# A change to a kernel

A Trainium2 kernel in raw Bass. Each change is traced through the code before it is run; then its result is given, and at the end why.

## The inputs

From the reference program:

~~~python
D_MODEL = 1024
BATCH = 1
SEQ = 256
DEPTH = 2
CHUNK = 64
N_A_LAYERS = DEPTH // 2
N_B_LAYERS = DEPTH - N_A_LAYERS
GMLP_BLOCK = 128
GMLP_WIDTH = D_MODEL
GMLP_GROUPS = 8
GMLP_GROUP_DIM = GMLP_WIDTH // GMLP_GROUPS
N_HEADS = 16
HEAD_DIM = D_MODEL // N_HEADS
LEFT_CHUNKS = 8
BAND = (LEFT_CHUNKS + 1) * CHUNK
PAD = LEFT_CHUNKS * CHUNK
REL_CLIP = 128
REL_SIZE = 2 * REL_CLIP + 1
D_FF = ((8 * D_MODEL // 3 + 127) // 128) * 128
CONV_WIDTH = 3
EPS = 1e-6
NEG_INF = -1e30
HEAD_DIM_2 = 64
N_HEADS_2 = D_MODEL // HEAD_DIM_2
FOX_HEADS = N_HEADS_2 // 2
SWA_HEADS = N_HEADS_2 - FOX_HEADS
SWA_KV_HEADS = max(1, SWA_HEADS // 4)
SWA_WINDOW = 128
Q_BLOCK = 128
DSA_HEADS = N_HEADS_2
DSA_KV_HEADS = max(1, DSA_HEADS // 4)
IDX_HEADS = 8
IDX_DIM = 64
DSA_TOPK_MAX = 256
D_FF_2 = 2816
N_EXPERTS = 8
TOP_K = 2
D_FF_EXPERT = 1408
ROPE_THETA = 10000.0
NORM_EPS = 1e-6
N_EVEN = (DEPTH + 1) // 2
N_ODD = DEPTH // 2
EVEN_IN = sum(EVEN_SPLITS)
ODD_IN = sum(ODD_SPLITS)
def setup_inputs(seed=0):
    out = dict(first_inputs(seed))
    for name, value in second_inputs(seed + 1).items():
        if name != "x":
            out[name + "_2"] = value
    return out
def setup_inputs(seed=0):
    import zlib
    import numpy as np
    out = dict(_drawn_inputs(seed))
    spreads = {}
    factors = {'a_v_norm_g': 3.639,
     'a_b_s': 3.695,
     'kv_norm_g': 4.077,
     'b_norm_g': 8.0,
     'f_conv_b': 3.828,
     'e_norm_mix_2': 3.711,
     'e_sinks_2': 6.449,
     'o_norm_mix_2': 3.004,
     'o_router_b_2': 20.397,
     'o_norm_ffn_2': 3.457}
    for name, (base, spread) in spreads.items():
        noise = np.random.default_rng([zlib.crc32(name.encode()), seed]).standard_normal(out[name].shape)
        drawn = base * np.exp(spread * noise) if base else spread * noise
        out[name] = __import__('jax').numpy.asarray(drawn.astype(out[name].dtype))
    for name, factor in factors.items():
        out[name] = (out[name] * factor).astype(out[name].dtype)
    return out
~~~

## The kernel

This version passes the check below. Parts that the changes do not touch are left out, as marked.

~~~python
from contextlib import ExitStack
import concourse.bass as bass
from concourse import mybir
F32 = mybir.dt.float32
F32R = mybir.dt.float32r
I32 = mybir.dt.int32
U32 = mybir.dt.uint32
ALU = mybir.AluOpType
ACT = mybir.ActivationFunctionType
AXX = mybir.AxisListType.X
P = 128
D = 1024
S = 256
NT = S // P
KT = D // P
DH = 64
NH = D // DH
FF = 2816
FK = FF // P
FE = 1408
NE = 8
W = 512
# ... lines 23 to 25 left out
AHEAD = 2
EXP = 18
EPS = 1e-6
NEG = -1e30
GONE = -3e38
E_IN = 2312
O_IN = 2120
E_ORDER = (3, 4, 0, 1, 2)
G_ORDER = (2, 3, 0, 1)
O_ORDER = (3, 4, 0, 1, 2)
# ... lines 36 to 50 left out
C_GA, C_GKV, C_GB, C_GF0, C_GF1, C_GEM, C_GEF, C_GOM, C_GOF = (KT * n for n in range(9))
C_CW = 9 * KT
C_CB = C_CW + 2 * 3 * 2 * FK
C_BS = C_CB + 2 * 2 * FK
C_AB = C_BS + KT
C_C = C_AB + 2 * 6 * KT
C_END = C_C + KT
# ... lines 58 to 61 left out
def slots_of(kt, w):
    if kt * w <= SLOT:
        return [kt]
    return ([kt % 4] if kt % 4 else []) + [4] * (kt // 4)
ADA = 24
class Plan:
    def __init__(self):
        self.width, self.kind, self.q, self.at, self.qat, self.ada = [], [], [], {}, {}, []
        self.nq = 0
        left = [ADA, ADA]
        def add(widths, layer=None, first=0):
            for i, w in enumerate(widths):
# ... lines 74 to 77 left out
                if layer is not None and i >= first and i % 2 and left[layer]:
# ... lines 79 to 83 left out
                    self.ada.append((len(self.kind) - 1, layer, n))
        def begin(name):
            self.at[name], self.qat[name] = len(self.kind), self.nq
        def proj(name, n, order=None, kt=KT, layer=None, first=0):
            begin(name)
# ... lines 89 to 97 stand in the diff
        proj("attn_out", D, layer=0)
        proj("up1", 2 * FF)
        proj("down1", D, kt=FK, layer=0)
        assert not left[0]
# ... lines 102 to 120 left out
    def up(self, name, k=1):
        self.n[name] = self.n.get(name, 0) + k
        return self(name)
# ... lines 124 to 134 left out
def build_program(nc, x_in, cols_in, rows_in, vg_in, fg1_in, fg_in, pos_in, ws_in, toep_in, rw_in, stream_in, out):
    PL = Plan()
    AT, QAT = PL.at, PL.qat
    ctx = ExitStack()
    with ctx:
# ... lines 140 to 142 left out
        def sem(name):
            if name not in sems:
                sems[name] = ctx.enter_context(nc.semaphore(name))
            return sems[name]
        h = sb("h", [P, NT, D])
        tok = sb("tok", [P, 3 * NT * D])
        xhi = sb("xhi", [P, KT, S], F32R)
        xlo = sb("xlo", [P, KT, S], F32R)
# ... lines 151 to 154 left out
        ident = sb("ident", [P, P])
        ones = sb("ones", [P, P])
# ... lines 157 to 159 left out
        cols = sb("cols", [P, C_END])
# ... lines 161 to 166 left out
        acc = sb("acc", [P, W])
        st = sb("st", [P, 64])
# ... lines 169 to 171 left out
        ps = ctx.enter_context(nc.psum_tensor("ps", [P, 8, 512], F32))
# ... lines 173 to 184 left out
        with nc.sbuf_tensor("ahi", [P, FK, S], F32R) as ahi, nc.sbuf_tensor("alo", [P, FK, S], F32R) as alo:
# ... lines 186 to 188 left out
        TA, TB, TC = (tok[:, n * NT * D:(n + 1) * NT * D].rearrange("p (t d) -> p t d", t=NT) for n in range(3))
        te = tok[:, 0:NT * E_W].rearrange("p (t d) -> p t d", t=NT)
        to = tok[:, 0:NT * O_IN].rearrange("p (t d) -> p t d", t=NT)
        xT_c = tok[:, 2 * NT * D:3 * NT * D].rearrange("p (k s) -> p k s", k=KT)
        ab = tok[:, 2048:3072].rearrange("p (t c) -> p t c", t=NT)
# ... lines 194 to 199 left out
        SM_C, PT_C = (sm_0, sm_1, two_of(tok[:, 0:768])), (two_of(tok[:, 1024:1792]), two_of(tok[:, 2048:2816]))
# ... lines 201 to 211 left out
        ws = lf[:, 0:1024].rearrange("p (g j) -> p g j", g=KT)
        wsT = lf[:, 1024:2048].rearrange("p (g i) -> p g i", g=KT)
        vg = lf[:, 2048:3072]
        xT_b = lf[:, 0:2048].rearrange("p (k s) -> p k s", k=KT)
# ... lines 216 to 242 left out
        CHUNKED = [head(half(qT, hh, hh // 2), half(kT, hh, hh // 2), TC[:, :, hh * DH:(hh + 1) * DH],
                        lambda t, hh=hh: bias[:, hh, S - (t + 1) * P:S], hh) for hh in range(NH)]
        EVEN = ([head(fqT[:, hh], fkT[:, hh], te[:, :, E_FV + hh * DH:E_FV + (hh + 1) * DH],
# ... lines 246 to 250 left out
        for units, bufs in ((CHUNKED, SM_C), (EVEN, SM_E), (ODD, SM_O)):
# ... lines 252 to 260 left out
        def _(sp):
            sp.dma_start(h[:, :, :], x_in.rearrange("o (t p) d -> p (o t) d", p=P)).then_inc(sem("x_landed"), 16)
            sp.dma_start(cols[:, :], cols_in).then_inc(sem("cols_landed"), 16)
            def load(s, i=None, src=None):
# ... lines 265 to 267 left out
                src = s if src is None else src
                at = stream_in[src, :, 0:w] if i is None else stream_in[bass.ds(i * EXP + src, 1), :, 0:w].rearrange("o p n -> p (o n)")
# ... lines 270 to 292 left out
            sp.dma_start(TC[:, 0, :], fg_in.to_broadcast([P, D])).then_inc(sem("fg_landed"), 16)
            for t in range(NT):
                sp.wait_ge(sem("y_ready"), t + 1)
                sp.dma_start(out[0, t * P:(t + 1) * P, :], TA[:, t, :]).then_inc(sem("stored"), 16)
            sp.wait_ge(sem("stored"), 16 * NT)
        @block.gpsimd
        def _(g):
            g.memset(ident[:, :], 0.0).then_inc(sem("pool"), 1)
            g.memset(ones[:, :], 1.0).then_inc(sem("pool"), 1)
# ... lines 302 to 315 left out
            g.wait_ge(sem("h_added"), 4)
            g.dma_start(bias, toep_in).then_inc(sem("toep_landed"), 16)
            g.wait_ge(sem("toep_landed"), 16)
            g.memset(bias[0:DH, :, P + DH:S], NEG).then_inc(sem("bias_ready"), 1)
        @block.tensor
        def _(pe):
# ... lines 322 to 329 left out
            def product(width, kt, xh, xl, tiles=NT, i=None, at_slot=None, early=False, mid=None, after=None):
                pr_ = chunk_n[0] % 2
                chunk_n[0] += 1
                if T.n.get("acc", 0) > 1:
                    pe.wait_ge(sem("acc_free"), T("acc", 1))
                k0 = 0
                parts = slots_of(kt, width)
                for j, n in enumerate(parts):
# ... lines 338 to 344 left out
                    for t in range(NT):
                        for k in range(n):
                            kk = k0 + k
                            last = mm3(ps[:, 2 * pr_ + t, 0:width], xh[:, kk, t * P:(t + 1) * P], xl[:, kk, t * P:(t + 1) * P],
# ... lines 349 to 369 stand in the diff
                        late()
                    while 2 * made[0] < k:
# ... lines 372 to 378 stand in the diff
                    if t and wait:
                        wait()
                    for k in range(4):
                        last = pe.transpose(trb(k // 2)[:, k % 2, t * P:(t + 1) * P], src[:, t, k * P:(k + 1) * P], ident[:, :])
                        if t and k % 2:
                            last.then_inc(sem("tr"), 1)
                            T.up("tr")
                for r in range(2):
                    pe.wait_ge(sem("tr_free"), T("tr", 1))
                    for t in range(NT):
                        for k in range(2):
                            kk = 4 + 2 * r + k
                            last = pe.transpose(trb(r)[:, k, t * P:(t + 1) * P], src[:, t, kk * P:(kk + 1) * P], ident[:, :])
                    last.then_inc(sem("tr"), 1)
                    T.up("tr")
            def rounds(srcs, first=0):
                for r in range(0, len(srcs), 2):
                    n = first + r // 2
                    if T.n.get("tr", 0) - (n > 0) > 0:
                        pe.wait_ge(sem("tr_free"), T("tr", 1 if n else 0))
                    for k in range(r, min(r + 2, len(srcs))):
                        for t in range(NT):
                            src = srcs[k](t)
                            last = pe.transpose(trb(n % 2)[0:src.shape[1], k - r, t * P:(t + 1) * P], src, ident[:, :])
                    last.then_inc(sem("tr"), 1)
                    T.up("tr")
            def norm_tail(src):
                pe.wait_ge(sem("xn"), T.up("xn"))
                tail(src, lambda: pe.wait_ge(sem("xn"), T.up("xn")))
            def x_ready():
                pe.wait_ge(sem("x_ready"), T.up("x_ready", 2))
                late_x[0] = True
            def transposes(n, i=None):
                pe.wait_ge(sem("tok_ready"), T.up("tok_ready"))
                pe.wait_ge(sem("tr_free"), T("tr"))
                for f in range(n):
                    for t in range(NT):
                        last = pe.transpose(ps[:, 6 + f // 2, (f % 2) * S + t * P:(f % 2) * S + (t + 1) * P],
# ... lines 417 to 430 stand in the diff
                    return
                if turned[0]:
                    pe.wait_ge(sem("ada_taken"), turned[0])
# ... lines 434 to 438 left out
            def broadcast_gates():
                pe.wait_ge(sem("gwide"), T.up("gwide"))
                pe.wait_ge(sem("acc_free"), T("acc"))
# ... lines 442 to 448 stand in the diff
                cols_made = turned_before(name)
                if cols_made:
                    pe.wait_ge(sem("ada_taken"), cols_made)
# ... lines 452 to 469 left out
                def values(p):
                    g = p // 2
                    if p % 2 == 0 and g >= 2:
                        pe.wait_ge(sem("att_o"), bg + g - 1)
                    pe.wait_ge(sem("att_c0"), b + p + 1)
                    pe.wait_ge(sem("att_c1"), b + p + 1)
                    for kk in range(NT):
                        for e in range(2):
                            o = ps[e * DH:(e + 1) * DH, 2 * (1 - sc) + g % 2, p % 2 * S + kk * P:(p % 2 + 1) * S]
                            m = pe.matmul(o, units[2 * p + e]["v"][:, kk, :], pT[p % 2][:, e, kk * S:kk * P + S],
                                          start=kk == 0, stop=kk == NT - 1)
                    m.then_inc(sem("att_pv"), 1)
# ... lines 482 to 490 left out
                def groups(j, k):
                    if j == 0:
                        pe.wait_ge(sem("att_o"), bg + 2)
# ... lines 494 to 531 stand in the diff
            proj(W, after=lambda j: two(TB, 2 + j))
            pe.wait_ge(sem("acc_free"), T("acc", 1))
            two(TA, 0)
            two(TA, 1)
            pe.wait_ge(sem("acc_free"), T("acc"))
# ... lines 537 to 545 stand in the diff
            pe.wait_ge(sem("gates_ready"), 1)
            width = [w for _, w in chunks_of(E_IN, E_ORDER)]
            te_of = lambda c, w=P: (lambda t: te[:, t, c:c + w])
            proj(width[0])
# ... lines 550 to 563 left out
            def fox_heads(j):
                if j == 0:
                    pe.wait_ge(sem("fox_ready"), 1)
                    pe.wait_ge(sem("acc_free"), T("acc"))
# ... lines 568 to 573 left out
            pe.wait_ge(sem("acc_free"), T("acc"))
# ... lines 575 to 582 left out
            width = [w for _, w in chunks_of(O_IN, O_ORDER)]
# ... lines 584 to 590 left out
            pe.wait_ge(sem("acc_free"), T("acc"))
            for u in range(16):
# ... lines 593 to 596 left out
                pe.matmul(ps[:, 2 + u % 4, 0:(t + 1) * P], iqT[r0:r0 + DH, ih // 2, t * P:(t + 1) * P],
                          ikT[r0:r0 + DH, 0:(t + 1) * P], start=True, stop=True).then_inc(sem("ix_psum"), 1)
# ... lines 599 to 605 left out
            pe.wait_ge(sem("acc_free"), T("acc"))
# ... lines 607 to 610 left out
            pe.wait_ge(sem("acc_free"), T("acc"))
# ... lines 612 to 660 left out
                    m.then_inc(sem("w_used"), 1)
# ... lines 662 to 681 left out
                    m.then_inc(sem("w_used"), 1)
# ... lines 683 to 703 left out
            pe.sem_inc(sem("w_used"), AHEAD)
# ... lines 705 to 732 left out
        def _(act):
            T = Tally()
            act.dma_start(ws, ws_in.rearrange("o g i j -> i (o g) j")).then_inc(sem("ws_landed"), 16)
            act.dma_start(gates[:, 0, :], fg1_in.to_broadcast([P, D])).then_inc(sem("fg1_landed"), 16)
            act.dma_start(vg, vg_in.to_broadcast([P, D])).then_inc(sem("consts_landed"), 16)
# ... lines 738 to 743 left out
            def split(n, i=None, per=0):
                while pos[0] < min(n, top[0]):
                    q = pos[0]
                    pos[0] += 1
                    s = PL.s_of[q]
                    w = PL.width[s]
                    act.wait_ge(sem(f"landed{s % RAW}"), 16 * (s // RAW + 1) if i is None else i * (16 * (EXP // RAW)) + 16 * (s // RAW + 1))
# ... lines 751 to 769 stand in the diff
                    if scale is None:
                        act.activation(dst[:, 2 * r:2 * r + 2, :], trb(r % 2), ACT.Copy).then_inc(sem("tr_free"), 1)
                        continue
                    for j in range(2):
                        k = 2 * r + j
                        kw = {} if shift is None else dict(bias=shift[:, k:k + 1])
                        m = act.activation(dst[:, k, :], trb(r % 2)[:, j, :], ACT.Identity, scale=scale[:, k:k + 1], **kw)
                    m.then_inc(sem("tr_free"), 1)
            def copies(dsts, scale=1.0, first=0):
                for r, d in enumerate(dsts, first):
                    act.wait_ge(sem("tr"), T.up("tr"))
                    src = trb(r % 2)[0:d.shape[0], 0:d.shape[1], :]
                    act.activation(d, src, ACT.Copy, scale=scale).then_inc(sem("tr_free"), 1)
            chunk_n = [0]
            def next_pair(w=W):
                chunk_n[0] += 1
                return pair((chunk_n[0] - 1) % 2, w)
            def chunk(slots=2):
# ... lines 788 to 793 stand in the diff
                if heads:
                    src = src.rearrange("p t (h d) -> p t h d", h=heads)
                act.activation(dst, src, func, scale=scale).then_inc(sem("acc_free"), 1)
            def residual(kt=KT):
                for _ in range(2):
                    used[0] += len(slots_of(kt, W))
# ... lines 800 to 805 stand in the diff
                cb = C_CB + layer * 2 * FK
                def evac(first=False):
# ... lines 808 to 814 stand in the diff
                    for f in range(4):
                        c = (f % 2) + (f // 2) * FK + 2 * j
                        sc, bi = cols[:, cw + 4 * FK + c:cw + 4 * FK + c + 1], cols[:, cb + c:cb + c + 1]
                        m = act.activation(conv[:, f, :], ps[:, 6 + f // 2, (f % 2) * S:(f % 2 + 1) * S], ACT.Identity,
                                           scale=sc, bias=bi)
# ... lines 820 to 823 left out
                evac(first=True)
                for j in range(n - 1):
                    evac()
# ... lines 827 to 833 stand in the diff
                    act.wait_ge(sem("sg_used"), T("sg_used"))
                act.activation(sg[:, :, 0:m], next_pair(2 * m)[:, :, m:2 * m], ACT.Silu).then_inc(sem("silu"), 1)
                T.up("sg_used")
            def gated_ffn():
                n = FK // 2
                for j in range(n):
                    evac_gated(256)
                residual(FK)
                T.up("tr", n)
            def attention(units, pT):
# ... lines 844 to 856 left out
                def copy(p):
# ... lines 858 to 860 left out
                    act.activation(pT[p % 2][:, 1, :], ps[:, 7, 0:3 * P], ACT.Copy).then_inc(sem("att_c1"), 1)
                def hi(g):
                    act.wait_ge(sem("att_pv"), b + 2 * g + 2)
                    act.activation(xhi[:, 2 * g:2 * g + 2, :], ps[:, 2 * (1 - sc) + g % 2, :].rearrange("p (k s) -> p k s", k=2),
                                   ACT.Copy).then_inc(sem("att_oh"), 1)
# ... lines 866 to 873 left out
                split(used[0] + SPL)
                hi(3)
                T.up("att", n)
# ... lines 877 to 893 stand in the diff
                    act.wait_ge(sem("angle"), 1)
                    for table, k in ((sinT, 1), (cosT, 3)):
# ... lines 896 to 926 stand in the diff
                act.activation(gates[:, :, :].rearrange("p m (n c) -> p (m n) c", c=W), ps[:, 0:4, :], ACT.Copy)\
                    .then_inc(sem("gates_ready"), 1)
            act.wait_ge(sem("h_normed"), NT)
            stats(h, False)
# ... lines 931 to 936 left out
            act.activation(lgf[:, 1], lgf[:, 2], ACT.Exp, scale=-1.0).then_inc(sem("lgf_act"), 1)
# ... lines 938 to 960 left out
            for n, (c, w) in enumerate(chunks_of(O_IN, O_ORDER)):
                take(to[:, :, c:c + w], w=w)
                if n == 1:
                    act.wait_ge(sem("rope_done"), 2)
                    act.activation(ikd[:, :, 0, :], to[:, :, 2048:2112], ACT.Copy)
                    act.activation(ikd[:, :, 1, :], to[:, :, 2048:2112], ACT.Copy).then_inc(sem("kd_ready"), 1)
# ... lines 967 to 989 left out
            def take_gathered(between=lambda: None):
                for b in range(2):
# ... lines 992 to 994 left out
                    for k in range(4):
                        kk = 4 * b + k
                        m = act.activation(xg[:, kk, :], ps[:, 5 + 2 * b, k * P:(k + 1) * P], ACT.Identity,
                                           scale=scl2[:, 1, 1, kk:kk + 1], bias=shf2[:, 1, 1, kk:kk + 1])
# ... lines 999 to 1003 left out
                act.wait_ge(sem("w_used"), i * EXP + used[0])
# ... lines 1005 to 1018 left out
                act.wait_ge(sem("w_used"), i * EXP + used[0])
# ... lines 1020 to 1064 left out
        def _(dve):
# ... lines 1066 to 1068 left out
            def link(ins):
                ins.then_inc(sem("dve"), 1)
                dve.wait_ge(sem("dve"), T.up("dve"))
            top = [QAT["end"]]
            seen = [0]
            def split(n, i=None, per=0):
                while pos[0] < min(n, top[0]):
                    q = pos[0]
                    pos[0] += 1
                    s = PL.s_of[q]
                    w = PL.width[s]
                    dve.wait_ge(sem("hi_done"), q + 1 if i is None else i * per + (q + 1))
                    dve.tensor_tensor(wlo[:, q % SPL, 0:w], raw[:, s % RAW, 0:w], whi[:, q % SPL, 0:w].bitcast(F32),
                                      ALU.subtract).then_inc(sem("lo_done"), 1)
                    if s + 1 < len(PL.kind) and PL.kind[s + 1] == "a":
                        modulate(s + 1)
            def modulate(s):
                _, layer, n = PL.ada[seen[0]]
# ... lines 1087 to 1113 left out
            def ada_cols(g):
                layer, c = divmod(g, ADA // 2)
# ... lines 1116 to 1118 left out
                dst = (shf2, scl2, gcol)[kind][:, layer, part, half:half + 4]
                m = dve.tensor_tensor(dst, ps[:, 4, 0:4], cols[:, b0:b0 + 4], ALU.add)
                if kind == 1:
                    link(m)
                    g0 = (C_GEM, C_GEF, C_GOM, C_GOF)[2 * layer + part] + half
                    m = dve.scalar_tensor_tensor(dst, dst, 1.0, cols[:, g0:g0 + 4], ALU.add, ALU.mult)
                m.then_inc(sem("ada_taken"), 1)
            def chunk(wait=True, slots=2):
                used[0] += slots
# ... lines 1128 to 1147 stand in the diff
                    x = src[:, 2 * r:2 * r + 2, :]
                    link(dve.tensor_copy(xhi[:, 2 * r:2 * r + 2, :], x))
                    dve.tensor_tensor(xlo[:, 2 * r:2 * r + 2, :], x, xhi[:, 2 * r:2 * r + 2, :].bitcast(F32), ALU.subtract)\
                        .then_inc(sem("x_ready"), 1)
            chunk_n = [0]
            def next_pair():
                chunk_n[0] += 1
                return (chunk_n[0] - 1) % 2
            def skip(n, slots=2):
                for _ in range(n):
                    chunk(wait=False, slots=slots)
                    next_pair()
            def add_h(pr_, n, t, gate=None):
                hs = h[:, t, n * W:(n + 1) * W]
                if gate is None:
                    return dve.tensor_tensor(hs, ps[:, 2 * pr_ + t, :], hs, ALU.add)
# ... lines 1164 to 1170 stand in the diff
                for t in range(NT):
                    m = add_h(pr_, 0, t, gate)
# ... lines 1173 to 1178 stand in the diff
                        dve.wait_ge(sem("t0_done"), T.up("t0_done"))
                    else:
                        dve.wait_ge(sem("w_used"), used[0])
                    add_h(pr_, 1, t, gate).then_inc(sem("h_added"), 1)
# ... lines 1183 to 1188 stand in the diff
                def convolve(j):
                    dve.wait_ge(sem("conv_a"), T.up("conv_a"))
                    for tap, d in ((1, 1), (0, 2)):
                        for f in range(4):
                            c = cw + tap * 2 * FK + (f % 2) + (f // 2) * FK + 2 * j
                            o = conv[:, f, d:S]
                            src = ps[:, 6 + f // 2, (f % 2) * S:(f % 2 + 1) * S - d]
# ... lines 1196 to 1212 left out
                def evac():
                    chunk(wait=False)
                    next_pair()
                    dve.wait_ge(sem("tok_ready"), T.up("tok_ready"))
                    dve.sem_inc(sem("acc_free"), 1)
                    T.up("acc")
                evac()
                for j in range(n - 1):
                    evac()
# ... lines 1222 to 1228 stand in the diff
                hi, lo = ahi[:, 2 * j:2 * j + f, :], alo[:, 2 * j:2 * j + f, :]
                link(dve.tensor_copy(hi, src))
                dve.tensor_tensor(lo, src, hi.bitcast(F32), ALU.subtract).then_inc(sem("a_ready"), 1)
                dve.wait_ge(sem("a_ready"), T.up("a_ready"))
                dve.sem_inc(sem("tr_free"), 1)
            def multiply(m, first=False):
                chunk(wait=False)
# ... lines 1236 to 1239 left out
                dve.tensor_tensor(ab[:, :, 0:m], pair(pr_, m), sg[:, :, 0:m], ALU.mult).then_inc(sem("tok_ready"), 1)
                dve.wait_ge(sem("tok_ready"), T.up("tok_ready"))
                dve.sem_inc(sem("acc_free"), 1)
                dve.sem_inc(sem("sg_used"), 1)
                T.up("acc")
            def gated_ffn(gate):
                n = FK // 2
                multiply(256, first=True)
                for j in range(n - 1):
                    multiply(256)
                    turn_in(j, 2)
                split(used[0] + SPL)
                turn_in(n - 1, 2)
                residual(gate, kt=FK)
            def widen_gates(layer):
                take_cols((layer + 1) * (ADA // 2))
                dve.wait_ge(sem("ada_taken"), (layer + 1) * (ADA // 2))
                g = gcol[:, layer, :, :].rearrange("p m k -> p (m k)").unsqueeze(2).to_broadcast([P, 2 * KT, P])
                dve.tensor_copy(gwide, g).then_inc(sem("gwide"), 1)
            def attention(units, name, sm, pT):
# ... lines 1260 to 1263 left out
                def mask(p):
# ... lines 1265 to 1267 left out
                    for u in (2 * p, 2 * p + 1):
                        first = st[:, 8 + u:9 + u] if units is EVEN and u >= 8 else -GONE
                        for t in range(NT):
                            m = dve.tensor_tensor_reduce(units[u]["sm"][:, parts(t)], ps[:, (4 if p % 2 else 2 * sc) + u % 2, parts(t)],
                                                         units[u]["mask"](t), -1.0, first, ALU.add, ALU.min, neg_max(u, t))
# ... lines 1273 to 1283 left out
                def copy(p):
# ... lines 1285 to 1287 left out
                    dve.tensor_copy(pT[p % 2][:, 0, :], ps[:, 6, 0:3 * P]).then_inc(sem("att_c0"), 1)
# ... lines 1289 to 1306 left out
            def rope(v, heads, t, rt=rt):
# ... lines 1308 to 1312 left out
                dve.tensor_tensor(r[0], x1, cb, ALU.mult)
                dve.tensor_tensor(r[1], x2, sb_, ALU.mult)
                dve.tensor_tensor(r[2], x2, cb, ALU.mult)
                link(dve.tensor_tensor(r[3], x1, sb_, ALU.mult))
# ... lines 1317 to 1327 stand in the diff
            NF = DH // 2
            link(dve.tensor_copy(st[:, 24:26], posi[:, :]))
            for t in range(NT):
                m = dve.tensor_scalar(rot[:, 0, t * NF:(t + 1) * NF], rows[:, R_IF:R_IF + NF], st[:, 24 + t:25 + t], None, ALU.mult)
            link(m)
            for k, quarter in ((1, 0.0), (3, 0.25)):
# ... lines 1334 to 1336 left out
                link(dve.scalar_tensor_tensor(rot[:, k, :], rot[:, 2, :], -TWO_PI_B, rot[:, k, :], ALU.mult, ALU.add))
                link(dve.scalar_tensor_tensor(rot[:, k, :], rot[:, 2, :], -TWO_PI_C, rot[:, k, :], ALU.mult, ALU.add))
                link(dve.tensor_scalar(rot[:, k, :], rot[:, k, :], quarter * 2 * PI, 3.1415925, ALU.add, ALU.min))
                m = dve.tensor_scalar(rot[:, k, :], rot[:, k, :], -3.1415925, None, ALU.max)
# ... lines 1341 to 1379 stand in the diff
            widen_gates(0)
            tail(xT_c)
            skip(2)
            T.up("acc", 2)
            dve.wait_ge(sem("acc_free"), T("acc"))
# ... lines 1385 to 1389 left out
            dve.tensor_scalar(lgf[:, 2], lgf[:, 1], 1.0, None, ALU.add).then_inc(sem("lgf"), 1)
# ... lines 1391 to 1404 left out
            dve.tensor_scalar(of_head(E_FK, DH + 1), cum, -1.0, None, ALU.mult).then_inc(sem("fox_ready"), 1)
# ... lines 1406 to 1419 left out
            dve.wait_ge(sem("acc_free"), T("acc"))
# ... lines 1421 to 1425 left out
            def rotate(first, heads):
                dve.wait_ge(sem("acc_free"), T.up("acc"))
# ... lines 1428 to 1452 left out
            for n in range(TOPK // 8):
                src = score if n == 0 else left
# ... lines 1455 to 1531 left out
            def product(j, i):
                m = 256 if j < 5 else P
                used[0] += 2
                split(used[0] + AHEAD, i, EXP)
                dve.wait_ge(sem("x_silu"), T.up("x_silu"))
                dve.tensor_tensor(abx[:, j % 2, 0:m], ps[:, (2, 0, 1)[j % 3], 0:m], sgx[:, 0:m], ALU.mult).then_inc(sem("x_tok"), 1)
# ... lines 1538 to 1615 left out
                dve.tensor_tensor(h[:, t, :], macc[:, t, :], h[:, t, :], ALU.add).then_inc(sem("h_added"), 1)
# ... lines 1617 to 1628 left out
    def proj(w, order=None):
        kt = w.shape[0] // P
        blocks = w.reshape(kt, P, -1)
        for c, n in chunks_of(w.shape[1], order):
            k0 = 0
            for m in slots_of(kt, n):
                put(blocks[k0:k0 + m, :, c:c + n])
                k0 += m
    def side_by_side(up, gate, width=256):
# ... lines 1638 to 1662 left out
    for s, layer, n in pl.ada:
# ... lines 1664 to 1675 left out
    cols = np.concatenate([by_feature(v) for v in (
        a["a_norm_g"], a["kv_norm_g"], a["b_norm_g"], a["f_norm_g"][0], a["f_norm_g"][1],
        a["e_norm_mix_2"], a["e_norm_ffn_2"], a["o_norm_mix_2"], a["o_norm_ffn_2"],
        a["f_conv_w"], a["f_conv_b"], a["a_b_s"], a["e_ada_b_2"], a["o_ada_b_2"], a["c_2"])], axis=1)
# ... lines 1680 to 1695 left out
~~~

## The check

Each version is built for the chip and then run in the instruction-level simulator with its race detector on. The run must end, and the outputs must be finite and agree with the reference within bounds. A version can fail by a data race, a semaphore race, a deadlock, NaN or inf, wrong values, a read of memory that it has not written, or a refusal by the build. The simulator fills memory that was never written with NaN and refuses most reads of bytes that still belong to an earlier tile.

## Change 1, to the kernel above

~~~diff
--- before.py
+++ after.py
@@ -89,9 +89,9 @@
             add([k * w for _, w in chunks_of(n, order) for k in slots_of(kt, w)], layer, first)
         def expert():
             add([SLOT] * 10 + [SLOT // 2] * 2 + [SLOT] * 5 + [SLOT // 2])
-        proj("gmlp_in", 2 * D, G_ORDER, layer=0, first=4)
+        proj("gmlp_in", 2 * D, G_ORDER)
         proj("gmlp_out", D, layer=0)
-        proj("up0", 2 * FF)
+        proj("up0", 2 * FF, layer=0, first=18)
         proj("down0", D, kt=FK, layer=0)
         proj("kv", 2 * D, layer=0)
         proj("q", D, layer=0)
@@ -349,21 +349,21 @@
                                        wh[:, k, :], wl[:, k, :], kk == 0, kk == kt - 1)
                         if early and j == len(parts) - 1 and t == 0:
                             last.then_inc(sem("t0_done"), 1)
-                        if mid is not None and j == 0 and t == 0:
-                            mid()
+                        if mid is not None and t == 0:
+                            mid(j)
                     last.then_inc(sem("w_used"), 1)
                     ada_turn(PL.s_of[q] + 1)
                     if after is not None:
                         after(j)
                     k0 += n
                 T.up("acc")
-            def proj(width, early=False, after=None):
+            def proj(width, early=False, mid=None, after=None):
                 def second_half(j, k):
                     if k > 4 and late_x[0]:
                         pe.wait_ge(sem("x_ready"), T.up("x_ready", 2))
                         late_x[0] = False
-                product(width, KT, xhi, xlo, at_slot=second_half, early=early, after=after)
-            def down(kt, late):
+                product(width, KT, xhi, xlo, at_slot=second_half, early=early, mid=mid, after=after)
+            def down(kt, late, after=None):
                 made = [0]
                 def hidden_ready(j, k):
                     if j == 2:
@@ -372,7 +372,7 @@
                         made[0] += 1
                         pe.wait_ge(sem("a_ready"), T.up("a_ready"))
                 product(W, kt, ahi, alo, at_slot=hidden_ready)
-                product(W, kt, ahi, alo, early=True)
+                product(W, kt, ahi, alo, early=True, after=after)
             def tail(src, wait=None):
                 pe.wait_ge(sem("tr_free"), T("tr"))
                 for t in range(NT):
@@ -417,14 +417,30 @@
                                             ab[:, t, f * P:(f + 1) * P], ident[:, :])
                 last.then_inc(sem("tr"), 1)
                 T.up("tr")
-            def gated_ffn(n_tr):
+            block_of = lambda src, k: (lambda t: src[:, t, k * P:(k + 1) * P])
+            two = lambda src, r: rounds([block_of(src, 2 * r), block_of(src, 2 * r + 1)], first=r)
+            def lead(slots):
+                def after(j):
+                    if j == slots - 2:
+                        pe.wait_ge(sem("acc_free"), T("acc"))
+                        two(h, 0)
+                        two(h, 1)
+                return after
+            def rest(n):
+                def mid(j):
+                    if j == 0:
+                        pe.wait_ge(sem("h_added"), NT * n)
+                        two(h, 2)
+                        two(h, 3)
+                return mid
+            def gated_ffn(n_tr, mid=None, after=None):
                 n = FK // 2
                 x_ready()
                 for j in range(n):
-                    proj(W)
+                    proj(W, mid=None if j else mid)
                     if j:
                         transposes(n_tr)
-                down(FK, lambda: transposes(n_tr))
+                down(FK, lambda: transposes(n_tr), after)
             turned = [0]
             def ada_turn(s):
                 if (s, turned[0] // (ADA // 2), 2 * (turned[0] % (ADA // 2)) + 1) not in PL.ada:
@@ -442,7 +458,7 @@
                 for m_ in range(2 * KT):
                     m = pe.matmul(ps[:, m_ // 4, m_ % 4 * P:(m_ % 4 + 1) * P], gwide[:, m_, :], ident[:, :], start=True, stop=True)
                 m.then_inc(sem("gates_psum"), 1)
-            def attention(units, name, sm, pT):
+            def attention(units, name, sm, pT, after=None):
                 n = len(units) // 2
                 b, bg = T.n.get("att", 0), T.n.get("att", 0) // 2
                 sc = chunk_n[0] % 2
@@ -494,38 +510,43 @@
                         pe.wait_ge(sem("att_m"), 2 * (b + n))
                     else:
                         pe.wait_ge(sem("att_o"), bg + 4)
-                product(W, KT, xhi, xlo, at_slot=groups, mid=lambda: values(n - 1))
-                product(W, KT, xhi, xlo, early=True)
+                product(W, KT, xhi, xlo, at_slot=groups, mid=lambda j: None if j else values(n - 1))
+                product(W, KT, xhi, xlo, early=True, after=after)
             pe.wait_ge(sem("consts"), 1)
+            pe.wait_ge(sem("x_landed"), 16)
+            tail(h)
+            x_ready()
+            proj(W)
             pe.wait_ge(sem("ws_landed"), 16)
             for g in range(KT):
-                m = pe.transpose(ps[:, g // 4, (g % 4) * P:(g % 4 + 1) * P], ws[:, g, :], ident[:, :])
+                m = pe.transpose(ps[:, 4 + g // 4, (g % 4) * P:(g % 4 + 1) * P], ws[:, g, :], ident[:, :])
             m.then_inc(sem("wsT_psum"), 1)
-            norm_tail(TA)
+            proj(W)
+            proj(W)
+            def spatial(j):
+                if j == 0:
+                    pe.wait_ge(sem("vn_ready"), NT)
+                    pe.wait_ge(sem("wsT_ready"), 2)
+                    pe.wait_ge(sem("acc_free"), 3)
+                    for g in range(KT):
+                        pe.matmul(ps[:, (0, 1, 4, 5)[g // 2], (g % 2) * S:(g % 2 + 1) * S].rearrange("p (t c) -> p t c", t=NT),
+                                  wsT[:, g, :], TB[:, :, g * P:(g + 1) * P], start=True, stop=True).then_inc(sem("spatial"), 1)
+            def gated(r, at):
+                def mid(j):
+                    if j == at:
+                        pe.wait_ge(sem("gz_ready"), 2 * r + 4)
+                        two(TA, r)
+                        two(TA, r + 1)
+                return mid
+            proj(W, mid=gated(0, 1), after=spatial)
             x_ready()
-            pe.wait_ge(sem("wsT_ready"), 1)
-            for c in range(4):
-                proj(W)
-            pe.wait_ge(sem("vn_ready"), NT)
-            pe.wait_ge(sem("wsT_ready"), 2)
-            pe.wait_ge(sem("acc_free"), 4)
-            for g in range(KT):
-                pe.matmul(ps[:, g // 2, (g % 2) * S:(g % 2 + 1) * S].rearrange("p (t c) -> p t c", t=NT),
-                          wsT[:, g, :], TB[:, :, g * P:(g + 1) * P], start=True, stop=True).then_inc(sem("spatial"), 1)
-            pe.wait_ge(sem("gz_ready"), KT)
-            tail(TA)
+            proj(W, mid=gated(2, 0))
+            proj(W, early=True, after=lead(2))
+            gated_ffn(4, rest(1), lead(6))
             x_ready()
-            for c in range(2):
-                proj(W, early=c)
-            norm_tail(TA)
-            gated_ffn(4)
-            norm_tail(TA)
-            x_ready()
-            block_of = lambda src, k: (lambda t: src[:, t, k * P:(k + 1) * P])
-            two = lambda src, r: rounds([block_of(src, 2 * r), block_of(src, 2 * r + 1)], first=r)
-            proj(W, after=lambda j: two(TA, 0) if j == 1 else None)
-            proj(W, after=lambda j: two(TA, 1 + j))
-            proj(W, after=lambda j: two(TA, 3) if j == 0 else None)
+            proj(W, mid=rest(2), after=lambda j: two(h, 0) if j == 1 else None)
+            proj(W, after=lambda j: two(h, 1 + j))
+            proj(W, after=lambda j: two(h, 3) if j == 0 else None)
             proj(W)
             x_ready()
             proj(W, after=lambda j: two(TB, j))
@@ -537,9 +558,8 @@
             two(TA, 2)
             two(TA, 3)
             pe.wait_ge(sem("tr_free"), T("tr"))
-            attention(CHUNKED, "attn_out", SM_C, PT_C)
-            norm_tail(TA)
-            gated_ffn(4)
+            attention(CHUNKED, "attn_out", SM_C, PT_C, lead(2))
+            gated_ffn(4, rest(3))
             norm_tail(TA)
             broadcast_gates()
             x_ready()
@@ -751,19 +771,19 @@
                     if q >= SPL:
                         act.wait_ge(sem("w_used"), q - SPL + 1 if i is None else i * per + (q - SPL + 1))
                     act.activation(whi[:, q % SPL, 0:w], raw[:, s % RAW, 0:w], ACT.Copy).then_inc(sem("hi_done"), 1)
-            def stats(src, added=True):
-                act.activation(st[:, 26:27], ones[:, 0:1], ACT.Sqrt)
+            def squares(src, added=True):
                 for t in range(NT):
                     if added:
                         act.wait_ge(sem("h_added"), T.up("h_added"))
-                    if t:
-                        act.wait_ge(sem("sq"), T("sq"))
-                    T.up("sq")
-                    act.activation(ps[:, 6:8, :], src[:, t, :].rearrange("p (a b) -> p a b", a=2),
-                                   ACT.Square, accum_out=st[:, t:t + 1]).then_inc(sem("sq"), 1)
+                    act.activation(TA[:, t, :], src[:, t, :], ACT.Square, accum_out=st[:, t:t + 1]).then_inc(sem("sq"), 1)
+            def roots():
                 for t in range(NT):
                     act.wait_ge(sem("ms"), T.up("ms"))
                     act.activation(st[:, 4 + t:5 + t], st[:, 2 + t:3 + t], ACT.Sqrt).then_inc(sem("rms"), 1)
+            def stats(src, added=True):
+                act.activation(st[:, 26:27], ones[:, 0:1], ACT.Sqrt)
+                squares(src, added)
+                roots()
             def tail(dst, scale=None, shift=None, rounds=range(4)):
                 for r in rounds:
                     act.wait_ge(sem("tr"), T.up("tr"))
@@ -788,6 +808,13 @@
                 used[0] += slots
                 split(used[0] + AHEAD)
                 act.wait_ge(sem("w_used"), used[0])
+            def by_tile(dst, src, func):
+                for t in range(NT):
+                    m = act.activation(dst[:, t], src[:, t], func, scale=st[:, 6 + t:7 + t])
+                return m
+            def take_scaled(dst, func=ACT.Copy):
+                chunk()
+                by_tile(dst, next_pair(), func).then_inc(sem("acc_free"), 1)
             def take(dst, func=ACT.Copy, w=W, scale=1.0, heads=None):
                 chunk(len(slots_of(KT, w)))
                 src = next_pair(w)
@@ -800,6 +827,21 @@
                     split(used[0] + AHEAD)
                     next_pair()
                 T.up("acc", 2)
+            def residual_then(gain, kt=KT):
+                used[0] += len(slots_of(kt, W))
+                split(used[0] + AHEAD)
+                next_pair()
+                used[0] += len(slots_of(kt, W))
+                split(used[0] + 1)
+                next_pair()
+                tail(xT_c, gain, rounds=(0, 1))
+                split(used[0] + 2)
+                T.up("acc", 2)
+                squares(h)
+                tail(xT_c, gain, rounds=(2, 3))
+                act.activation(st[:, 26:27], ones[:, 0:1], ACT.Sqrt)
+                roots()
+                act.wait_ge(sem("rinv"), T.up("rinv", NT))
             def conv_ffn(layer):
                 n = FK // 2
                 cw = C_CW + layer * 3 * 2 * FK
@@ -808,7 +850,7 @@
                     chunk()
                     if not first:
                         act.wait_ge(sem("tr"), T("tr", -1))
-                    act.activation(ab, next_pair(), ACT.Copy).then_inc(sem("tok_ready"), 1)
+                    by_tile(ab, next_pair(), ACT.Copy).then_inc(sem("tok_ready"), 1)
                 def convolve(j):
                     act.wait_ge(sem("tr"), T.up("tr"))
                     act.wait_ge(sem("conv_used"), T("conv_used"))
@@ -827,7 +869,6 @@
                     convolve(j)
                 split(used[0] + SPL)
                 convolve(n - 1)
-                residual(FK)
             def evac_gated(m):
                 chunk()
                 if T.n.get("sg_used", 0):
@@ -877,17 +918,22 @@
             T.up("conv_used")
             act.wait_ge(sem("consts"), 1)
             act.wait_ge(sem("x_landed"), 16)
+            act.wait_ge(sem("cols_landed"), 16)
+            tail(xT_c, cols[:, C_GA:C_GA + KT], rounds=(0, 1))
+            split(2)
+            tail(xT_c, cols[:, C_GA:C_GA + KT], rounds=(2, 3))
             stats(h, False)
-            split(2)
-            act.wait_ge(sem("wsT_psum"), 1)
-            act.activation(wsT.rearrange("p (b g) i -> p b (g i)", b=2), ps[:, 0:2, :], ACT.Copy).then_inc(sem("wsT_ready"), 1)
-            act.wait_ge(sem("cols_landed"), 16)
-            tail(xT_c, cols[:, C_GA:C_GA + KT])
+            act.wait_ge(sem("rinv"), T.up("rinv", NT))
             for n in range(4):
                 dst = (TB if n < 2 else TA)[:, :, (n % 2) * W:(n % 2 + 1) * W]
-                take(dst, ACT.Gelu_apprx_tanh)
+                if n == 3:
+                    split(used[0] + 2 + AHEAD)
+                    tail(xT_c, rounds=(0, 1))
+                take_scaled(dst, ACT.Gelu_apprx_tanh)
                 T.up("acc")
                 if n == 0:
+                    act.wait_ge(sem("wsT_psum"), 1)
+                    act.activation(wsT.rearrange("p (b g) i -> p b (g i)", b=2), ps[:, 4:6, :], ACT.Copy).then_inc(sem("wsT_ready"), 1)
                     act.activation(cs[:, :], cols[:, C_C:C_C + KT], ACT.Silu).then_inc(sem("cs"), 1)
                 if n == 1:
                     act.wait_ge(sem("consts_landed"), 16 * 4)
@@ -896,31 +942,27 @@
                         act.activation(table[:, :, :].rearrange("p t f -> p (t f)"), rot[:, k, :], ACT.Sin).then_inc(sem("tables"), 1)
                     act.wait_ge(sem("acc_free"), 2)
                     stats(TB, False)
-            tail(xT_c)
-            residual()
-            stats(h)
-            tail(xT_c, cols[:, C_GF0:C_GF0 + KT])
+            tail(xT_c, rounds=(2, 3))
+            residual_then(cols[:, C_GF0:C_GF0 + KT])
             conv_ffn(0)
-            stats(h)
-            tail(xT_c, cols[:, C_GKV:C_GKV + KT])
-            take(TB[:, :, 0:W])
+            residual_then(cols[:, C_GKV:C_GKV + KT], FK)
+            take_scaled(TB[:, :, 0:W])
             tail(xT_b, cols[:, C_GB:C_GB + KT], rounds=(0, 1))
-            take(TB[:, :, W:D])
+            take_scaled(TB[:, :, W:D])
             tail(xT_b, cols[:, C_GB:C_GB + KT], rounds=(2, 3))
-            take(TC[:, :, 0:W])
-            take(TC[:, :, W:D])
+            take_scaled(TC[:, :, 0:W])
+            take_scaled(TC[:, :, W:D])
             split(used[0] + AHEAD + 1)
             copies([kT[:, 2 * r:2 * r + 2, :] for r in range(2)])
-            take(TA[:, :, 0:W])
+            take_scaled(TA[:, :, 0:W])
             split(used[0] + AHEAD + 1)
             copies([kT[:, 2 * r:2 * r + 2, :] for r in range(2, 4)], first=2)
-            take(TA[:, :, W:D])
+            take_scaled(TA[:, :, W:D])
             copies([qT[:, 2 * r:2 * r + 2, :] for r in range(4)], scale=DH ** -0.5)
             attention(CHUNKED, PT_C)
-            residual()
-            stats(h)
-            tail(xT_c, cols[:, C_GF1:C_GF1 + KT])
+            residual_then(cols[:, C_GF1:C_GF1 + KT])
             conv_ffn(1)
+            residual(FK)
             stats(h)
             def take_gates():
                 act.wait_ge(sem("gates_psum"), T.up("gates_psum"))
@@ -1128,20 +1170,26 @@
                 split(used[0] + AHEAD)
                 if wait:
                     dve.wait_ge(sem("w_used"), used[0])
-            def normalise(src, dst, gain=None, name="xn"):
+            def moments():
                 for t in range(NT):
                     dve.wait_ge(sem("sq"), T.up("sq"))
                     dve.tensor_scalar(st[:, 2 + t:3 + t], st[:, t:t + 1], 1.0 / D, EPS, ALU.mult, ALU.add).then_inc(sem("ms"), 1)
+            def inverses():
                 for t in range(NT):
                     dve.wait_ge(sem("rms"), T.up("rms"))
-                    link(dve.reciprocal(st[:, 6 + t:7 + t], st[:, 4 + t:5 + t]))
+                    dve.reciprocal(st[:, 6 + t:7 + t], st[:, 4 + t:5 + t]).then_inc(sem("rinv"), 1)
+            def normalise(src, dst, gain=None, name="xn"):
+                moments()
+                for t in range(NT):
+                    dve.wait_ge(sem("rms"), T.up("rms"))
+                    link(dve.reciprocal(st[:, 28 + t:29 + t], st[:, 4 + t:5 + t]))
                     if gain is None:
-                        m = dve.tensor_scalar(dst[:, t, :], src[:, t, :], st[:, 6 + t:7 + t], None, ALU.mult)
+                        m = dve.tensor_scalar(dst[:, t, :], src[:, t, :], st[:, 28 + t:29 + t], None, ALU.mult)
                     else:
-                        m = dve.scalar_tensor_tensor(dst[:, t, :], src[:, t, :], st[:, 6 + t:7 + t], gain, ALU.mult, ALU.mult)
+                        m = dve.scalar_tensor_tensor(dst[:, t, :], src[:, t, :], st[:, 28 + t:29 + t], gain, ALU.mult, ALU.mult)
                     m.then_inc(sem(name), 1)
-            def tail(src):
-                for r in range(4):
+            def tail(src, rounds=range(4)):
+                for r in rounds:
                     if used[0] and r % 2 == 0:
                         dve.wait_ge(sem("w_used"), used[0] - 1 + r // 2)
                     dve.wait_ge(sem("tr_free"), T.up("tr"))
@@ -1164,7 +1212,7 @@
                 tmp = TB[:, t, n * W:(n + 1) * W]
                 link(dve.tensor_tensor(tmp, ps[:, 2 * pr_ + t, :], gates[:, gate, n * W:(n + 1) * W], ALU.mult))
                 return dve.tensor_tensor(hs, tmp, hs, ALU.add)
-            def residual(gate=None, kt=KT):
+            def residual(gate=None, kt=KT, lead=False):
                 slots = len(slots_of(kt, W))
                 chunk(slots=slots)
                 pr_ = next_pair()
@@ -1173,6 +1221,8 @@
                 m.then_inc(sem("acc_free"), 1)
                 used[0] += slots
                 split(used[0] + 1)
+                if lead:
+                    tail(xT_c, (0, 1))
                 pr_ = next_pair()
                 for t in range(NT):
                     if t == 0:
@@ -1183,6 +1233,12 @@
                 T.up("acc", 2)
                 dve.wait_ge(sem("h_added"), T.up("h_added", NT))
                 dve.sem_inc(sem("acc_free"), 1)
+            def residual_then(kt=KT):
+                residual(kt=kt, lead=True)
+                split(used[0] + 2)
+                moments()
+                tail(xT_c, (2, 3))
+                inverses()
             def conv_ffn(layer):
                 n = FK // 2
                 cw = C_CW + layer * 3 * 2 * FK
@@ -1222,7 +1278,6 @@
                     convolve(j)
                 split(used[0] + SPL)
                 convolve(n - 1)
-                residual(kt=FK)
             def turn_in(j, f):
                 dve.wait_ge(sem("tr"), T.up("tr"))
                 src = trb(0)[:, 0:f, :]
@@ -1317,11 +1372,11 @@
                 dve.tensor_tensor(x1, r[0], r[1], ALU.subtract)
                 link(dve.tensor_tensor(x2, r[2], r[3], ALU.add))
             dve.sem_inc(sem("conv_used"), 1)
-            normalise(h, TA)
+            tail(xT_c, (0, 1))
             split(2)
-            dve.wait_ge(sem("wsT_ready"), 1)
-            dve.memset(wsT[DH:P, :, 0:DH], 0.0).then_inc(sem("wsT_ready"), 1)
-            tail(xT_c)
+            tail(xT_c, (2, 3))
+            moments()
+            inverses()
             skip(1)
             dve.wait_ge(sem("cols_landed"), 16)
             dve.wait_ge(sem("consts_landed"), 16 * 4)
@@ -1341,39 +1396,50 @@
                 if k == 1:
                     link(m)
             m.then_inc(sem("angle"), 1)
+            dve.wait_ge(sem("wsT_ready"), 1)
+            dve.memset(wsT[DH:P, :, 0:DH], 0.0).then_inc(sem("wsT_ready"), 1)
             dve.tensor_scalar(st[:, 16:24], rows[:, R_SK:R_SK + 8], -1.0, None, ALU.mult)
             dve.wait_ge(sem("pool"), 5)
             link(dve.tensor_copy(iota[:, :], iotai[:, :]))
             skip(1)
             normalise(TB, TB, vg, "vn_ready")
             skip(1)
-            skip(1)
+            used[0] += 2
+            next_pair()
+            split(used[0] + 1)
+            def gate_tokens(groups):
+                for g in groups:
+                    dve.wait_ge(sem("spatial"), g // 2 * 2 + 2)
+                    u = TA[:, :, g * P:(g + 1) * P]
+                    s_ = ps[:, (0, 1, 4, 5)[g // 2], (g % 2) * S:(g % 2 + 1) * S].rearrange("p (t c) -> p t c", t=NT)
+                    dve.scalar_tensor_tensor(u, s_, cols[:, C_BS + g:C_BS + g + 1], u, ALU.add, ALU.mult).then_inc(sem("gz_ready"), 1)
+            dve.wait_ge(sem("acc_free"), 3)
+            gate_tokens(range(4))
+            split(used[0] + AHEAD)
+            tail(xT_c, (0, 1))
             T.up("acc", 4)
             dve.wait_ge(sem("acc_free"), 4)
-            for g in range(KT):
-                dve.wait_ge(sem("spatial"), g // 2 * 2 + 2)
-                u = TA[:, :, g * P:(g + 1) * P]
-                s_ = ps[:, g // 2, (g % 2) * S:(g % 2 + 1) * S].rearrange("p (t c) -> p t c", t=NT)
-                dve.scalar_tensor_tensor(u, s_, cols[:, C_BS + g:C_BS + g + 1], u, ALU.add, ALU.mult).then_inc(sem("gz_ready"), 1)
-            tail(xT_c)
-            residual()
-            normalise(h, TA)
-            tail(xT_c)
+            gate_tokens(range(4, 8))
+            tail(xT_c, (2, 3))
+            residual_then()
             conv_ffn(0)
-            normalise(h, TA)
-            tail(xT_c)
-            skip(4)
+            residual_then(FK)
+            skip(3)
+            used[0] += 2
+            next_pair()
+            split(used[0] + 1)
+            tail(xT_b, (0, 1))
+            split(used[0] + 2)
+            tail(xT_b, (2, 3))
             T.up("acc", 4)
-            tail(xT_b)
             skip(2)
             T.up("acc", 2)
             T.up("tr", 8)
             dve.wait_ge(sem("bias_ready"), 1)
             attention(CHUNKED, "attn_out", SM_C, PT_C)
-            residual()
-            normalise(h, TA)
-            tail(xT_c)
+            residual_then()
             conv_ffn(1)
+            residual(kt=FK)
             dve.wait_ge(sem("fg1_landed"), 16)
             normalise(h, h, gates[:, 0, :], "h_normed")
             normalise(h, TA)
~~~

### Trace

**1. Hunks in order.**
- Plan: layer-0 ada slots leave `gmlp_in` (first=4) for `up0` (first=18).
- `product`: `mid` becomes `mid(j)` on every slot at t==0. `proj` and `down` forward hooks.
- PE: new `lead`, `rest`, `spatial`, `gated`; transposes read `h`. wsT transposes move to banks 4,5 and spatial results to 0,1,4,5.
- ACT: `Square` writes `TA` instead of banks 6,7. New `by_tile`, `take_scaled` (scale st 6,7) and `residual_then`.
- DVE: `moments`, `inverses` (sem `rinv`); `normalise` uses st 28,29; `tail` takes rounds; gate tokens split in two.

**2. Plan count.** Does `assert not left[0]` still hold? Taking two slots per 512-wide chunk of kt=8, `gmlp_in` has 8 slots, so odd i from 4 gives 5,7: two. `up0` has 11 chunks, 22 slots, so from 18 gives 19,21: two. The total is unchanged, and all of it still precedes `kv`, so later cut-offs stay put. The body of `add` is left out.

**3. Algebra.** `xT_c` is now h·gain, and 1/rms is per token. Tokens are output partitions, so `scale=st[:, 6 + t:7 + t]` in `by_tile` applies it exactly. Gelu receives scale·psum. K, V and Q all come from the same h, so one pair st 6,7 serves kv and q. Does anything overwrite 6,7 between? `normalise(TB, TB, vg, ...)` at n==1 writes 28,29 instead. That is what keeps n=2,3 right. Columns 24:26 and 26 are distinct from 28,29; the definition of `neg_max` is left out.

**4. Start.** PE waits `consts`, then `x_landed`, then `tail(h)`: tr=2 after four blocks, then each `trb` round waits tr_free 1, then 2. ACT waits `cols_landed`, does rounds 0,1, `split(2)`, rounds 2,3. DVE does tail(0,1), split(2), tail(2,3) and reaches x_ready 4. PE `x_ready` takes 2, `second_half` takes 4. Then ACT squares, DVE moments, ACT roots, DVE inverses, rinv 2. No cycle appears.

**5. TA as scratch.** Could `squares` overwrite live TA? At n==1, TA holds nothing yet; `roots` waits `ms`, which follows both `sq`, before n==2 writes TA. In `residual_then` the write follows `h_added` from DVE, which comes after the PE transposes of TA were consumed. Stages that still use `normalise(h, TA)` had TA free by then. Dropping the sq wait between t values is harmless, since `TA[:, t, :]` and `st[:, t:t+1]` are disjoint.

**6. wsT and banks 4,5.** PE transposes after proj 0; ACT copies banks 4:6 after `wsT_psum` at n==0 and raises `wsT_ready`; DVE memsets and raises it to 2. DVE waits for it only after raising `angle`, which ACT needs at n==1, so no circular wait. `spatial` waits wsT_ready 2, vn_ready 2 and acc_free 3, so banks 0,1 (chunks 0,2) and 4,5 are free. The running fourth chunk is in banks 2,3.

**7. Gated transposes.** In chunk 3, slot 6: w_used 7, then spatial. In slot 7, t==0, `gated(0,1)` waits gz_ready 4. DVE gets there by acc_free 3 and spatial 2, 4; it does not need slot 7. ACT at n==3 runs `split(10)`, then tail rounds 0,1, before waiting w_used 8. DVE `tail(xT_c, (0, 1))` has used=8 and waits w_used 7, so xhi k 0..3 are free; slot 7 reads k 4..7. PE then finishes t=1, ACT takes n==3, acc_free 4.
DVE handles g=4..7 with banks 4,5; spatial 6, 8.
PE `gated(2,0)` at gmlp_out slot 8 waits gz_ready 8. x_ready: 6 before it, 8 at slot 9. No deadlock.

**8. Bank 4 against ada.** `ada_cols` reads `ps[:, 4, 0:4]`. The first ada slot now follows gmlp_out i=1, slot 9, and PE passed gz_ready 8 in slot 8. That wait closes the collision. In `up0`, banks 0–3 and 6,7 are in use, not 4. The inner timing of `modulate` is left out.

**9. lead and rest.** gmlp_out chunk 1, j==0: PE waits acc_free 5, raised by DVE's add of t=1 for the first 512 columns, so h blocks 0..3 are final. `two(h, 0)`: tr_free 8; `two(h, 1)`: T−1. DVE `split(13)` precedes tail(0,1), waiting w_used 11; slot 12's weights are therefore ready. `rest(1)` waits h_added 2 in slot 12, after DVE's t0_done and w_used 12 waits, both already met by PE. ACT squares h, then tail(2,3). DVE moments precede its tail(2,3), which waits w_used 12, and PE's slot 13 waits the last x_ready. Weights for slot 13 come from `split(used[0] + 2)` before moments. Closed.

**10. Down layers.** With 6 slots `lead(6)` fires at j==4; DVE waits w_used U−1, which is slot U−2, already incremented before `after(j)`. `split(U+1)` needs at most an earlier slot for any ring of two or more. Banks 6,7 are free because `rounds` with n=0 waits the full tr_free. `ahi` is read there, not `xhi`.

**11. kv and q.** `rest(2)` waits h_added 4. `two(h,0)` follows slot 1 and needs all earlier tr_free, from ACT's tail(2,3) before its rinv wait. Later rounds wait one behind; ACT alternates take and tail in matching order. DVE `tail(xT_b,(0,1))` waits the first slot of chunk 3. TC becomes V only after ACT waited `rinv`, which follows DVE's last xT_c read.

**12. Attention.** `values(n - 1)` still runs once, at j==0, so V in TC and pT copies in banks 6,7 are finished before `lead(2)` in the second product. `rest(3)` expects 6: gmlp 2, down0 4, attention 6. Matches. After `conv_ffn(1)` plain `residual` and `norm_tail(TA)` remain with their `xn` counts.

**13. Semaphore owners.** acc_free is raised by ACT then DVE: DVE waits 4 before adding 5; ACT's later takes follow rinv, after DVE's `sem_inc`. `conv_ffn` evacuates with by_tile, whose second activation raises tok_ready; the Trainium skill's ScalarE FIFO covers the first.

**14. Operand legality.** Is `Copy` with a per-partition scale allowed? The Trainium skill's ScalarE page says scale may be an immediate or a [128,1] pointer, and its table page notes Copy has special operand handling without forbidding this. The skill does not say more, so some build risk stays. Square into SBUF with an accumulator is legal.

**15. Weighing.** No printed line gives a certain fault. The riskiest new access is spatial's use of banks 4,5 beside the ada columns, closed by `pe.wait_ge(sem("gz_ready"), 2 * r + 4)`. Residual risks are Copy with a pointer scale, unseen aliases of st 28,29, and unseen modulate waits. The forecast is a pass.

Verdict before the run: it passes the check (chance of passing: 77 in 100).

### Result

The version passed the check. It also gave the right result on a Trainium2 chip.

## Why change 1 passed

A near version failed with a data race:

~~~text
RaceCondition: Single-core race (core 0)
READ(st) without proper synchronization with prior op WRITE(st) which is DVE instruction #41, but this READ is only synchronized with DVE instructions through #40.
Prior Instruction I-8938 : DVE Reciprocal wait:S[rms]>=3 out=[dt.float32@st_set+6:[[64, 128], [1, 1]]] in=[dt.float32@st_set+4:[[64, 128], [1, 1]]]  update:S[dve]++1
Current Instruction I-7112 : ACT Activation wait:S[w_used]>=6 out=[dt.float32@tok_set:[[6144, 128], [1, 512]]] in=[dt.float32@ps_set:[[4096, 128], [1, 512]], 0, dt.float32@st_set+6:[[64, 128], [1, 1]], 0] func=ActivationFunctionType.Gelu_apprx_tanh 
~~~

From that version to this one:

~~~diff
--- before.py
+++ after.py
@@ -1183,9 +1183,9 @@
                 for t in range(NT):
                     dve.wait_ge(sem("rms"), T.up("rms"))
-                    link(dve.reciprocal(st[:, 6 + t:7 + t], st[:, 4 + t:5 + t]))
+                    link(dve.reciprocal(st[:, 28 + t:29 + t], st[:, 4 + t:5 + t]))
                     if gain is None:
-                        m = dve.tensor_scalar(dst[:, t, :], src[:, t, :], st[:, 6 + t:7 + t], None, ALU.mult)
+                        m = dve.tensor_scalar(dst[:, t, :], src[:, t, :], st[:, 28 + t:29 + t], None, ALU.mult)
                     else:
-                        m = dve.scalar_tensor_tensor(dst[:, t, :], src[:, t, :], st[:, 6 + t:7 + t], gain, ALU.mult, ALU.mult)
+                        m = dve.scalar_tensor_tensor(dst[:, t, :], src[:, t, :], st[:, 28 + t:29 + t], gain, ALU.mult, ALU.mult)
                     m.then_inc(sem(name), 1)
             def tail(src, rounds=range(4)):
~~~

What the near version broke is the lifetime of `st[:, 6 + t:7 + t]`. `inverses()` puts 1/rms of h there, and `by_tile` on ScalarE reads it as `scale` for all four `gmlp_in` chunks. After chunk n==1, with no wait that holds back chunk n==2, VectorE runs `normalise(TB, TB, vg, "vn_ready")`. The line `link(dve.reciprocal(st[:, 28 + t:29 + t], st[:, 4 + t:5 + t]))` keeps that second statistic away from the live one.

The near version wrote columns 6 and 7 there. Its message names both ends. The VectorE Reciprocal waits `rms` >= 3, so it is the third root, TB's token tile 0 after h's two. It writes `st_set+6`. The ScalarE Gelu waits `w_used` >= 6, which is chunk n==2, and takes `st_set+6` as its scale. Nothing orders the two: ScalarE waits `rinv` once, before the four chunks, while `normalise`, whose `ms` signals come before that write, signals only `dve` and `vn_ready` after it. Ordering that write first would have scaled the chunk by TB's inverse instead of h's (not run).

The rule comes from the message and the code: an operand that one engine still reads may not be rewritten by another with no wait between. The overview page states the same hazard for unsynchronised engines.

The trace in hindsight. The forecast was right. Step 3 decided it: it asked what overwrites 6 and 7, and closed it with `normalise` writing 28,29, saying "That is what keeps n=2,3 right". The near version's race is exactly that overwrite. Step 15 nevertheless ranked banks 4,5 as the riskiest access; no run shown bears on that ranking.

The slot, `tr`, `x_ready`, `acc_free` and `h_added` counts hold on recount.

Steps 2, 3 and 8 rest partly on left-out lines: the body of `add`, `neg_max` and `modulate`. The result settles step 14's doubt about `Copy` with a pointer scale, in the simulator and on the chip. In the run made, it also settles the doubts in step 15 about aliases of 28,29 and the `modulate` waits.

To carry over. When a change moves a per-token scale from before a matmul to the later evacuations, check every write to that statistic's columns until the last evacuation has read it, including shared helpers such as `normalise` called in between on another engine.
